# A change to a kernel

A Trainium2 kernel in raw Bass for eight cores. Each change is traced through the code before it is run; then its result is given, and at the end why.

## The inputs

From the reference program:

~~~python
D_MODEL = 1024
BATCH = 8
SEQ = 2048
DEPTH = 2
DEC_BATCH = 128
DEC_SEQ = 1
A_WIDTH = D_MODEL * 3 // 8
A_DK = 64
A_DV = 64
A_HEADS = A_WIDTH // A_DK
B_WIDTH = D_MODEL * 3 // 8
B_DV = 64
B_HEADS = B_WIDTH // B_DV
B_DK = B_DV // 2
B_QK = B_HEADS * B_DK
GLA_RANK = 16
GLA_TAU = 16.0
C_WIDTH = D_MODEL - A_WIDTH - B_WIDTH
C_GROUP = 16
C_GROUPS = C_WIDTH // C_GROUP
C_STATE = 64
MIX_WIDTH = A_WIDTH + B_WIDTH + C_WIDTH
CHUNK = 64
NORM_EPS = 1e-6
IN_SIZES = (A_WIDTH, A_WIDTH, A_WIDTH, A_WIDTH, B_QK, B_QK, B_WIDTH, B_WIDTH, GLA_RANK, C_WIDTH, C_WIDTH)
IN_TOTAL = sum(IN_SIZES)
def setup_inputs(seed: int = 0) -> dict:
    key = jax.random.key(seed)
    ks = jax.random.split(key, 32)
    f32 = jnp.float32
    def nrm(k, shape, scale):
        return jax.random.normal(k, shape, f32) * scale
    log_dt = jax.random.uniform(ks[20], (DEPTH, C_GROUPS), f32,
                                minval=math.log(1e-3), maxval=math.log(1e-1))
    a_im = math.pi * jnp.arange(C_STATE, dtype=f32)
    return {
        'x_prompt': nrm(ks[0], (BATCH, SEQ, D_MODEL), 1.0),
        'x_sample': nrm(ks[1], (DEC_BATCH, DEC_SEQ, D_MODEL), 1.0),
        'state_hgrn': nrm(ks[2], (DEPTH, DEC_BATCH, A_HEADS, A_DK, A_DV), 0.5),
        'state_gla': nrm(ks[3], (DEPTH, DEC_BATCH, B_HEADS, B_DK, B_DV), 1.0),
        'state_s5_re': nrm(ks[4], (DEPTH, DEC_BATCH, C_GROUPS, C_STATE), 0.5),
        'state_s5_im': nrm(ks[5], (DEPTH, DEC_BATCH, C_GROUPS, C_STATE), 0.5),
        'norm_g': 1.0 + nrm(ks[6], (DEPTH, D_MODEL), 0.02),
        'w_in': nrm(ks[7], (DEPTH, D_MODEL, IN_TOTAL), D_MODEL ** -0.5),
        'hg_lb_logits': nrm(ks[8], (DEPTH, A_WIDTH), 0.5),
        'hg_norm_g': 1.0 + nrm(ks[9], (DEPTH, A_WIDTH), 0.02),
        'gla_w2': nrm(ks[10], (DEPTH, GLA_RANK, B_QK), GLA_RANK ** -0.5),
        'gla_b2': nrm(ks[11], (DEPTH, B_QK), 0.01),
        'gla_norm_g': 1.0 + nrm(ks[12], (DEPTH, B_WIDTH), 0.02),
        's5_A_re': -0.5 + nrm(ks[13], (DEPTH, C_GROUPS, C_STATE), 0.01),
        's5_A_im': a_im + nrm(ks[14], (DEPTH, C_GROUPS, C_STATE), 0.01),
        's5_B_re': nrm(ks[15], (DEPTH, C_GROUPS, C_STATE, C_GROUP), (2 * C_GROUP) ** -0.5),
        's5_B_im': nrm(ks[16], (DEPTH, C_GROUPS, C_STATE, C_GROUP), (2 * C_GROUP) ** -0.5),
        's5_C_re': nrm(ks[17], (DEPTH, C_GROUPS, C_GROUP, C_STATE), C_STATE ** -0.5),
        's5_C_im': nrm(ks[18], (DEPTH, C_GROUPS, C_GROUP, C_STATE), C_STATE ** -0.5),
        's5_D': nrm(ks[19], (DEPTH, C_WIDTH), 1.0),
        's5_log_dt': log_dt,
        's5_w_glu': nrm(ks[21], (DEPTH, C_WIDTH, C_WIDTH), C_WIDTH ** -0.5),
        's5_b_glu': nrm(ks[22], (DEPTH, C_WIDTH), 0.01),
        'w_out': nrm(ks[23], (DEPTH, MIX_WIDTH, D_MODEL), MIX_WIDTH ** -0.5),
        'final_norm_g': 1.0 + nrm(ks[24], (D_MODEL,), 0.02),
    }
~~~

## The kernel

This version passes the check below. Parts that the changes do not touch are left out, as marked.

~~~python
import math
import numpy as np
import ml_dtypes
from contextlib import ExitStack
import concourse.bass as bass
import concourse.mybir as mybir
from concourse.bass_utils import run_bass_kernel_spmd
F32 = mybir.dt.float32
BF16 = mybir.dt.bfloat16
I32 = mybir.dt.int32
AF = mybir.ActivationFunctionType
ALU = mybir.AluOpType
AX = mybir.AxisListType
NCORES = 8
D = 1024
INT = 3216
EPS = 1e-6
NT = 16
NP = NT // 2
NL = 2
# ... lines 21 to 64 left out
def pair_at(p):
    for l in range(NL):
        if NP * l <= p - BUBBLE * l < NP * (l + 1):
            return p - BUBBLE * l
    return None
# ... lines 70 to 94 left out
def build():
    nc = bass.Bass("TRN2", target_bir_lowering=False, dynamic_dma_scratch_size=8192)
    es = ExitStack()
    with es:
        NTOK = NT * 128
        NTOT = NT * NL
# ... lines 101 to 108 left out
        xsm = din("xsm", [16, D])
# ... lines 110 to 132 left out
        y0s = dint("y0s", [16, D])
# ... lines 134 to 179 left out
        X = b16("X", [128, 2, 8, 64])
# ... lines 181 to 183 left out
        TT = f32("TT", [128, 2112])
        th = X[:, :, :, :].rearrange("p r q n -> p (r q n)").bitcast(F32)
# ... lines 186 to 198 left out
        sx_in, sxb, sx = TT[0:16, 0:1024], TT[0:16, 1024:1536].bitcast(BF16), TT[0:16, 1024:2048]
# ... lines 200 to 235 left out
        dve_s = Steps(s["dve_s"], ["xs", "hk", "gz", "gq", "R0", "R1", "x1", "x1b", "R2", "R3", "ys", "R4", "R5", "R6", "R7", "ms0", "R8", "R9",
                                   "R10", "R11", "ms1", "oc", "ob0", "ob1", "mix", "r0", "r1"])
# ... lines 238 to 241 left out
        TAIL = (NP, NP)
        def tensor_program(pe):
# ... lines 244 to 310 left out
            def blk_T(T, n):
                P, c, a = T // 2, T % 2, BANK["T"][n]
                weights_ready(P, 24)
                pe.wait_ge(*freed["A%d" % a])
                for k in range(8):
                    i = pe.matmul(A[a][:, :], lhsT=hT[P % 2][:, k, c * 128:(c + 1) * 128], rhs=win[:, k, C_IA + 512 * n:C_IA + 512 * n + 512],
                                  start=(k == 0), stop=(k == 7))
                i.then_inc(s["T%d" % n], 1)
                freed["A%d" % a] = s["T%de" % n], T + 1
            def lg(P):
                pe.wait_ge(s["GLe"], 2 * P + 2)
                pe.wait_ge(s["w2l"], 16 * (P // NP + 1))
                pe.wait_ge(*freed["M"])
                for b in range(2):
                    i = pe.matmul(M[0:96, b * 256:(b + 1) * 256], lhsT=w2s[96:112, b * 96:(b + 1) * 96], rhs=rbT[96:112, :],
                                  tile_position=(96, 0))
                i.then_inc(s["lg"], 1)
                freed["M"] = s["lgx"], P + 1
# ... lines 329 to 405 left out
            def mix_transposes(T):
                pe.wait_ge(s["mix"], T + 1)
                pe.wait_ge(*freed["M"])
                for k in range(6):
                    i = pe.transpose(bf(M)[:, k * 128:(k + 1) * 128], mixb[:, k * 128:(k + 1) * 128], ident)
                i.then_inc(s["mxT"], 1)
                freed["M"] = s["mxe"], T + 1
# ... lines 413 to 422 left out
            def s5_out(Q, kc):
                pe.wait_ge(s["X"], Q + 1)
# ... lines 425 to 427 left out
                for r in range(4):
# ... lines 429 to 432 left out
                    for half in range(2):
                        for ri in range(2):
                            i = pe.matmul(o[:, half * 64:half * 64 + 64], lhsT=Cm[:, ri, q, 1 + 4 * half:5 + 4 * half, :].rearrange("p k e -> p (k e)"),
                                          rhs=X[:, ri, q, :], start=False, stop=(half == 1 and ri == 1))
# ... lines 437 to 446 left out
            def out_proj(T, n):
                a = "A%d" % BANK["o"][n] if T % 2 else "R%d" % n
                if n == 0:
                    weights_ready(T // 2, 30)
                    pe.wait_ge(s["mxe"], T + 1)
                    pe.wait_ge(s["oc"], T // 4 + 1)
                pe.wait_ge(*freed[a])
                for k in range(8):
                    w = mixT[:, T % NMT, k, :] if k < 6 else oc[:, k - 6, (T % 4) * 128:(T % 4 + 1) * 128]
                    i = pe.matmul(OB(T, n), lhsT=w, rhs=wout[:, k, n * 512:(n + 1) * 512], start=(k == 0), stop=(k == 7))
                i.then_inc(s["o%d" % n], 1)
                freed[a] = s["r%d" % n], T + 1
# ... lines 459 to 519 left out
                    for k in range(2):
                        i = pe.matmul(S[:, kc * 16:(kc + 1) * 16], lhsT=wgl[:, k, kc * 128:(kc + 1) * 128], rhs=ygs[:, k, :],
                                      start=(k == 0), stop=(k == 1))
                i.then_inc(*pe_s.up("gl"))
                freed["S"] = act_s.at("th", l)
            def sample_out(l):
                pe.wait_ge(*dve_s.at("mix", l))
                pe.wait_ge(*freed["A0"])
                for k in range(6):
                    i = pe.transpose(bf(A[0])[:, k * 16:(k + 1) * 16], sgs[:, k * 128:(k + 1) * 128], ident[0:16, 0:16])
                i.then_inc(*pe_s.up("mT"))
                freed["A0"] = act_s.at("mT", l)
                pe.wait_ge(*act_s.at("mT", l))
                pe.wait_ge(*dve_s.at("oc", l))
                for n in (0, 1):
                    pe.wait_ge(*freed["A%d" % n])
                    for k in range(8):
                        i = pe.matmul(A[n][0:16, :], lhsT=mTs[:, k, :], rhs=wout[:, k, n * 512:(n + 1) * 512], start=(k == 0), stop=(k == 7))
                    i.then_inc(*pe_s.up("o%d" % n))
                    freed["A%d" % n] = dve_s.at("r%d" % n, l)
            pe.wait_ge(s["ld_c"], 48)
            for i in range(-2, LAST + 1):
                Pm2, Pm1, P0, P1, P2 = (pair_at(i + d) for d in (-2, -1, 0, 1, 2))
                Qi = P0 // 2 if P0 is not None and P0 % 2 else None
                Qo = Pm1 // 2 if Pm1 is not None and Pm1 % 2 else None
                G = [i - pos(NP * l) for l in range(NL)]
                if Qo is not None:
                    s5_out(Qo, 0)
                    s5_out(Qo, 1)
                if P0 is not None:
                    blk_T(2 * P0, 0)
# ... lines 551 to 569 stand in the diff
                    att_H(2 * P0 + 1)
                    k_transposes(2 * P0 + 1)
                if P2 is not None:
                    x_transposes(2 * P2)
                if P1 is not None:
                    blocks_FA(P1)
                if Qo is not None:
                    s5_glu(Qo, 0)
                if P0 is not None:
                    for n in range(3):
                        blk_T(2 * P0 + 1, n)
                    att_G(2 * P0 + 1)
                    state(2 * P0 + 1)
                if Qo is not None:
                    s5_glu(Qo, 1)
                for l in range(NL):
                    if G[l] == 4:
                        sample_s5(l)
                if P1 is not None:
                    blocks_QA(P1)
                if P1 is not None:
                    blocks_ZU(P1)
                if P0 is not None:
                    mix_transposes(2 * P0)
                    out_H(2 * P0 + 1)
                    out_G(2 * P0 + 1)
                if P1 is not None:
                    lg(P1)
                for l in range(NL):
                    if G[l] == 2:
                        sample_x(l)
                    elif G[l] == 4:
                        sample_y(l)
                    elif G[l] == 6:
                        sample_glu(l)
                if Pm2 is not None:
                    for c in range(2):
                        for n in range(2):
                            out_proj(2 * Pm2 + c, n)
                if P2 is not None:
                    x_transposes(2 * P2 + 1)
                for l in range(NL):
                    if G[l] == 2:
                        sample_in(l)
                    if G[l] == 0:
                        tables_B(l)
                        tables_T(l)
                    elif G[l] == TAIL[l]:
                        sample_out(l)
        def scalar_program(a):
            own = Own(s["act_own"])
            def act(out, in_, func, **kw):
                return a.activation(out=out, in_=in_, func=func, **kw)
            def silu_set():
                a.preload_act_table_set("silu_and_others")
            def lnexp_set():
                a.preload_act_table_set("natural_log_exp_and_others")
            def tables_lb(l):
                a.wait_ge(*dve_p.at("dl", l))
                act(hs[:, 0:3], hs[:, 0:3], AF.Tanh, scale=0.5)
                act(c1h[:, :], c1h[:, :], AF.Tanh, scale=0.5).then_inc(*act_p.up("th"))
                lnexp_set()
                act(pv(l, "ldt"), pv(l, "ldt"), AF.Exp).then_inc(*act_p.up("dt"))
                a.wait_ge(*dve_p.at("c", l))
                act(lnc[:, :], c1[:, :], AF.Ln).then_inc(*act_p.up("lnc"))
            def tables_sin(l):
                s1, s2, sm = S1_, S2_, SM[l]
                silu_set()
                a.wait_ge(*dve_p.at("grid", l))
                act(s1[:, 0:520], g1_, AF.Abs)
                act(s1[:, 592:664], s1[:, 520:592], AF.Abs).then_inc(*own.up())
                act(FI[:, :, :].rearrange("p q n -> p (q n)"), g1_, AF.Sin)
                act(sm[:, 168:240], s1[:, 520:592], AF.Sin)
# ... lines 643 to 658 left out
            def square_x(T):
                a.wait_ge(s["ldx"], 16 * (T + 1))
                a.wait_ge(s["xT"], T)
                a.wait_ge(s["sqy"], max(0, T - T % 2 - NT - 8))
                act(xs[:, :], xin[:, :], AF.Square, accum_out=rs_x[:, 0:1]).then_inc(s["sqx"], 1)
# ... lines 664 to 673 left out
            def move_G(P, n):
# ... lines 675 to 678 left out
                if n:
                    a.wait_ge(s["lg"], P)
                    i = act(rbT[96:112, :], b[96:112, 0:256], AF.Copy)
                i.then_inc(s["GLe"], 1)
            def move_k(T):
                a.wait_ge(s["kTr"], T + 1)
                a.wait_ge(s["st"], T)
                act(kt[:, :], bf(M)[:, 0:576], AF.Copy).then_inc(s["kt"], 1)
# ... lines 687 to 700 left out
            def move_T(T, n):
# ... lines 702 to 704 left out
                if T == NT:
# ... lines 706 to 709 left out
                elif n == 1:
                    a.wait_ge(s["mix"], max(0, T - 1))
# ... lines 712 to 717 left out
            def square_o(T):
                a.wait_ge(s["oG"], T + 1)
                a.wait_ge(s["mix"], T)
                act(m1[:, :].rearrange("p (a b) -> p a b", a=2), o3(), AF.Square).then_inc(s["osq"], 1)
            def move_mix(T):
                a.wait_ge(s["mxT"], T + 1)
                a.wait_ge(s["o1"], max(0, T - NMT + 1))
                if T in (4, NT):
                    a.wait_ge(*dve_p.at("Gp", T // NT))
                    a.wait_ge(*pool_p.at("Cm", T // NT))
                act(mixT[:, T % NMT, :, :].rearrange("p k t -> p (k t)"), bf(M)[:, 0:768], AF.Copy).then_inc(s["mxe"], 1)
            def log_g(P):
                a.wait_ge(s["lg"], P + 1)
# ... lines 731 to 770 left out
            def square_y(T, nx):
                a.wait_ge(s["r1"], T + 1)
                a.wait_ge(s["r0"], T + 1)
                a.wait_ge(s["fin"], max(0, T - NT - 1))
                a.wait_ge(s["xT"], nx)
                a.wait_ge(s["sqy"], T - NT)
                act(xs[:, :], xr[T % 2][:, :], AF.Square, accum_out=rs_f[:, T % 2, 0:1]).then_inc(s["sqy"], 1)
            def sample_sq(l):
                a.wait_ge(s["ld_xs"], 16 * (2 * l + 1))
                act(sxb, sx_in, AF.Square, accum_out=ssm[0:16, 0:1]).then_inc(*act_s.up("sq"))
            def sample_hT(l):
                a.wait_ge(*pe_s.at("xT", l))
                act(hTs[:, :, :].rearrange("p k t -> p (k t)"), bf(A[0])[:, 0:128], AF.Copy).then_inc(*act_s.up("hT"))
# ... lines 784 to 816 left out
            def sample_gelu(l):
                a.wait_ge(*dve_s.at("ys", l))
                act(ygs[:, :, :].rearrange("p k t -> p (k t)"), ysS.rearrange("p k t -> p (k t)"), AF.Gelu_apprx_tanh).then_inc(*act_s.up("yg"))
            def sample_tanh(l):
                a.wait_ge(*pe_s.at("gl", l))
                for kc in range(2):
                    i = act(thS[:, kc, :], S[:, kc * 16:(kc + 1) * 16], AF.Tanh, scale=0.5, bias=hbg[:, kc:kc + 1])
                i.then_inc(*act_s.up("th"))
            def sample_mT(l):
                a.wait_ge(*pe_s.at("mT", l))
                act(mTs[:, 0:6, :].rearrange("p k t -> p (k t)"), bf(A[0])[:, 0:96], AF.Copy).then_inc(*act_s.up("mT"))
            def sample_sq2(l):
                a.wait_ge(*dve_s.at("r1", l))
                act(TT[0:16, 0:512].bitcast(BF16), sx, AF.Square, accum_out=ssm[0:16, 0:1]).then_inc(s["ssq2"], 1)
            a.wait_ge(s["ld_c"], 48)
            for i in range(-2, LAST + 1):
                Pm2, Pm1, P0, P1, P2 = (pair_at(i + d) for d in (-2, -1, 0, 1, 2))
                Qo = Pm1 // 2 if Pm1 is not None and Pm1 % 2 else None
                G = [i - pos(NP * l) for l in range(NL)]
                if Qo is not None:
                    a.preload_act_table_set("gelu_apprx_tanh_and_others")
                    gelu(Qo, 0)
                    gelu(Qo, 1)
                    for l in range(NL):
                        if G[l] == 6:
                            sample_gelu(l)
                silu_set()
                if i == NP:
                    tables_lb(1)
                    silu_set()
# ... lines 847 to 857 stand in the diff
                    tables_lb(0)
                    silu_set()
                for l in range(NL):
                    if G[l] == 2:
                        sample_sq(l)
# ... lines 863 to 868 stand in the diff
                if P2 is not None:
                    move_hT(2 * P2)
                if P1 is not None:
                    tanh_f(P1, 0)
                    tanh_f(P1, 1)
                if Qo is not None:
                    tanh_glu(Qo, 0)
                if P0 is not None:
                    for n in range(3):
                        move_T(2 * P0 + 1, n)
                if Qo is not None:
                    tanh_glu(Qo, 1)
# ... lines 881 to 902 stand in the diff
                    tables_sin(0)
                lnexp_set()
# ... lines 905 to 910 stand in the diff
                    exps(P1)
                for l in range(NL):
                    if G[l] == 4:
                        sample_eG(l)
                if Pm2 is not None and Pm2 >= NP:
                    nx = NTOT if P2 is None else 2 * P2 + 2
                    square_y(2 * Pm2, nx)
                    square_y(2 * Pm2 + 1, nx)
                for l in range(NL):
                    if G[l] == 2:
                        silu_set()
                        sample_in(l)
                    if G[l] == 0:
                        move_tables(l)
                    elif G[l] == TAIL[l]:
                        sample_mT(l)
                        if l == NL - 1:
                            sample_sq2(l)
        def vector_program(v):
            own = Own(s["dve_own"])
            def serial(i):
                i.then_inc(*own.up())
                v.wait_ge(*own.now())
            def mul(out, x, y):
                return v.tensor_tensor(out=out, in0=x, in1=y, op=ALU.mult)
            def add(out, x, y):
                return v.tensor_tensor(out=out, in0=x, in1=y, op=ALU.add)
            def sub(out, x, y):
                return v.tensor_tensor(out=out, in0=x, in1=y, op=ALU.subtract)
            def scale(out, x, c):
# ... lines 941 to 1078 left out
            def scans(P):
# ... lines 1080 to 1082 left out
                serial(v.tensor_reduce(out=hs[:, :], in_=l3[:, :, 0:64], axis=AX.X, op=ALU.add))
# ... lines 1084 to 1086 left out
                serial(v.tensor_reduce(out=gs[:, :], in_=g3[:, :, 0:64], axis=AX.X, op=ALU.add))
# ... lines 1088 to 1100 left out
            def state_in(T):
# ... lines 1102 to 1105 left out
                if T % NT == 0:
# ... lines 1107 to 1145 left out
            def reduce_o(T):
                v.wait_ge(s["osq"], T + 1)
                v.wait_ge(s["rs"], T)
                v.tensor_reduce(out=rs_h[:, 0, :], in_=m1[:, :].rearrange("p (h v) -> p h v", h=12), axis=AX.X,
                                op=ALU.add).then_inc(s["ms"], 1)
            def mix(T):
                v.wait_ge(s["rs"], T + 1)
                v.wait_ge(s["mxT"], T)
                o4 = O[:, :].rearrange("p (a b) -> p a b", a=2)[:, :, 0:384].rearrange("p a (h v) -> p a h v", h=6)
                r3 = rs_h[:, 1, :].rearrange("p (a h) -> p a h", a=2)
                mul(m1[:, :].rearrange("p (a h v) -> p a h v", a=2, h=6), o4, bl(r3, 64)).then_inc(s["mx1"], 1)
                v.wait_ge(s["mx1"], T + 1)
                v.wait_ge(s["T2e"], T + 1)
                if T % NT == 0:
                    v.wait_ge(*pool_p.at("Cm", T // NT))
                mul(mixb[:, :], m1[:, :], sg[:, T % 2, :]).then_inc(s["mix"], 1)
            def s5_e(Q, ri):
# ... lines 1163 to 1165 left out
                if ri == 0:
                    if n == 0 and l:
                        v.wait_ge(s["ss_y"], 16)
                    elif n == 1:
                        v.wait_ge(s["scr"], 112 * (l + 1))
                    elif n > 1:
# ... lines 1172 to 1178 left out
            def s5_scan(Q):
# ... lines 1180 to 1198 left out
                sub(X[:, 0, :, :], TA[0].rearrange(q64, q=8), TB[0].rearrange(q64, q=8))
                add(X[:, 1, :, :], TA[1].rearrange(q64, q=8), TB[1].rearrange(q64, q=8)).then_inc(s["X"], 1)
# ... lines 1201 to 1218 left out
            def final(T):
                v.wait_ge(s["rsy"], T - NT + 1)
                serial(scale(rs_f[:, T % 2, 2:3], rs_f[:, T % 2, 1:2], D ** 0.5))
                stt(xr[T % 2][:, :], xr[T % 2][:, :], rs_f[:, T % 2, 2:3], gfr[:, :], ALU.mult, ALU.mult).then_inc(s["fin"], 1)
            def sample_xs(l):
                v.wait_ge(*pool_s.at("rstd", l))
                scale2(sxb, sx_in, ssm[0:16, 2:3], D ** 0.5).then_inc(*dve_s.up("xs"))
# ... lines 1226 to 1233 left out
            def sample_read(l, k):
# ... lines 1235 to 1237 left out
                v.tensor_reduce(out=o_, in_=KV[k % 2].rearrange("p (k v) -> p v k", k=8), axis=AX.X, op=ALU.add).then_inc(*dve_s.up("R%d" % k))
# ... lines 1239 to 1241 left out
                if part == (7, 3)[m]:
                    serial(mul(ob[:, 2, :], ob[:, m, :], ob[:, m, :]))
                    v.tensor_reduce(out=ssm[0:96, 3 + m:4 + m], in_=ob[:, 2, :], axis=AX.X, op=ALU.add).then_inc(*dve_s.up("ms%d" % m))
# ... lines 1245 to 1272 left out
            def sample_mix(l):
                v.wait_ge(s["ldo"], 32 * (l + 1))
                mul(sgs[:, :], so_, sgs[:, :]).then_inc(*dve_s.up("mix"))
            def sample_res(l):
                v.wait_ge(s["ld_xs"], 32 * (l + 1))
                for n in range(2):
                    v.wait_ge(*pe_s.at("o%d" % n, l))
                    x_ = sx[:, n * 512:(n + 1) * 512]
                    add(x_, x_, A[n][0:16, :]).then_inc(*dve_s.up("r%d" % n))
            def sample_final():
                v.wait_ge(s["rstd2"], 1)
                serial(scale(ssm[0:16, 7:8], ssm[0:16, 2:3], D ** 0.5))
                stt(sx, sx, ssm[0:16, 7:8], gfr[0:16, :], ALU.mult, ALU.mult).then_inc(s["yo"], 1)
            v.memset(zz[:, :], 0.0)
            v.memset(Cm[:, :, :, :, :].rearrange("p r q k e -> p (r q k e)"), 0.0).then_inc(s["init"], 1)
            v.memset(attH[64:128, :, :, 0:64], 0.0)
            v.memset(attG[64:128, :, :, 0:64], 0.0).then_inc(s["init"], 1)
            v.wait_ge(s["ld_c"], 48)
            v.wait_ge(s["init"], 2)
            for i in range(-2, LAST + 1):
                Pm2, Pm1, P0, P1 = (pair_at(i + d) for d in (-2, -1, 0, 1))
                Qi = P0 // 2 if P0 is not None and P0 % 2 else None
                Qo = Pm1 // 2 if Pm1 is not None and Pm1 % 2 else None
                G = [i - pos(NP * l) for l in range(NL)]
                if i == -2:
                    tables_lb(0)
                    tables_bias(0)
                    tables_EF(0)
                    scale_win(0, 0)
                    tables_F(0)
                    scale_win(0, 1)
                    tables_B(0)
                if i == -1:
                    scale_win(0, 2)
                    tables_G(0, 0)
                if i == NP:
                    tables_lb(1)
                    tables_EF(1)
# ... lines 1311 to 1316 stand in the diff
                    elif G[l] == 5:
                        sample_read(l, 5)
                    elif G[l] == 7:
                        sample_read(l, 11)
                if P0 is not None:
                    mask_H(2 * P0)
                if Qi is not None:
                    s5_e(Qi, 0)
                if P0 is not None:
                    mask_G(2 * P0)
                    state_out(2 * P0)
                if Qi is not None:
                    s5_e(Qi, 1)
                for l in range(NL):
                    if G[l] == 0 and l:
                        tables_G(l, 0)
                    if G[l] == 4:
                        sample_read(l, 0)
                    elif G[l] == 6:
                        sample_read(l, 6)
                if P0 is not None:
                    state_in(2 * P0 + 1)
                    mask_H(2 * P0 + 1)
                    reduce_o(2 * P0)
                for l in range(NL):
                    if G[l] == 0:
                        tables_G(l, 4)
                    elif G[l] == 4:
                        sample_read(l, 1)
                    elif G[l] == 6:
# ... lines 1347 to 1349 left out
                if P0 is not None:
                    mask_G(2 * P0 + 1)
                    state_out(2 * P0 + 1)
                    mix(2 * P0)
# ... lines 1354 to 1361 left out
                for l in range(NL):
                    if G[l] == 2:
                        sample_xs(l)
                    elif G[l] == 4:
                        sample_s5(l)
                        sample_read(l, 2)
                    elif G[l] == 6:
                        sample_read(l, 8)
                if Qi is not None:
                    s5_scan(Qi)
                if Pm2 is not None:
                    residual(2 * Pm2)
                for l in range(NL):
                    if G[l] == 4:
                        sample_read(l, 3)
                    elif G[l] == 6:
                        sample_read(l, 9)
                if P1 is not None:
                    scans(P1)
                for l in range(NL):
                    if G[l] == 4:
                        sample_ys(l)
                if Pm2 is not None:
                    residual(2 * Pm2 + 1)
                if i == NP:
                    tables_B(1)
                for l in range(NL):
                    if G[l] == 4:
                        sample_read(l, 4)
                    elif G[l] == 6:
# ... lines 1392 to 1398 stand in the diff
                for l in range(NL):
                    g = G[l]
                    if g == 3:
                        sample_keys(l)
                    elif g == 7:
                        sample_gate(l)
                        for m in range(2):
                            sample_norm(l, m)
                    elif g == TAIL[l]:
                        sample_mix(l)
                        sample_res(l)
                        if l == NL - 1:
                            sample_final()
                if i == 0:
                    scale_wout(0)
                if i == NP - 1:
                    scale_win(1, 0)
                    scale_win(1, 1)
                if i == NP + 2:
                    scale_wout(1)
        def gpsimd_program(p):
            own = Own(s["pool_own"])
            def serial(i):
                i.then_inc(*own.up())
                p.wait_ge(*own.now())
            def power(out, x, n):
                r, c = x.shape
                serial(p.tensor_scalar(out=x, in0=x, scalar1=n * EPS, scalar2=None, op0=ALU.add))
                return p.tensor_tensor(out=out, in0=x, in1=mhalf[0:r, 0:c], op=ALU.pow)
            def weights_in(l, c):
                p.wait_ge(s[("FA", "ZU", "T2")[c]], NT * l)
                if l:
                    p.wait_ge(*pe_s.at("UC", l - 1))
                c0_, c1_ = CHUNKS[c]
                for h in range(2):
                    p.dma_start(out=win[:, 4 * h:4 * h + 4, c0_:c1_], in_=w_in[l, :, 4 * h:4 * h + 4, c0_:c1_]).then_inc(s["win%d" % c], 16)
            def weights_out(l):
                p.wait_ge(s["o1"], NT * l)
                if l:
                    p.wait_ge(*pe_s.at("o1", l - 1))
                for h in range(2):
                    p.dma_start(out=wout[:, 4 * h:4 * h + 4, :], in_=w_out[l, :, 4 * h:4 * h + 4, :]).then_inc(s["wout"], 16)
            def weights_gate(l):
                p.wait_ge(s["lg"], NP * l)
                if l:
                    p.wait_ge(*pe_s.at("z", l - 1))
                p.dma_start(out=w2s[96:112, :], in_=w2[l, :, :]).then_inc(s["w2l"], 16)
            def weights_glu(l):
                p.wait_ge(s["gl"], 8 * l)
                if l:
                    p.wait_ge(*pe_s.at("gl", l - 1))
                p.dma_start(out=wgl[:, :, :].rearrange("p k e -> p (k e)"), in_=wglu[l, :, :]).then_inc(s["wgll"], 16)
            def tables_C(l):
                k8, k16 = "p (k q) -> p k q", "p (k q c) -> p k q c"
                p.wait_ge(*dve_p.at("pow", l))
                p.wait_ge(s["yq"], 8 * l)
                sm = SM[l]
                Pr3, Pi3 = sm[:, 96:168].rearrange(k8, k=9), sm[:, 168:240].rearrange(k8, k=9)
                nr3, ni3 = sm[:, 240:312].rearrange(k8, k=9), sm[:, 312:384].rearrange(k8, k=9)
                Cr, Ci = (pv(l, n).rearrange("p (q c) -> p q c", q=8) for n in ("Cr", "Ci"))
                a_, b_ = (t.rearrange(k16, k=3, q=8) for t in PT)
                sh = [128, 3, 8, 16]
                for k0 in (0, 3, 6):
                    for ri, (Pa, Xa, Pb, Xb) in enumerate(((Pr3, Cr, ni3, Ci), (nr3, Ci, ni3, Cr))):
                        p.tensor_tensor(out=a_, in0=Pa[:, k0:k0 + 3, :].unsqueeze(3).broadcast_to(sh), in1=Xa.unsqueeze(1).broadcast_to(sh),
                                        op=ALU.mult)
                        serial(p.tensor_tensor(out=b_, in0=Pb[:, k0:k0 + 3, :].unsqueeze(3).broadcast_to(sh),
                                               in1=Xb.unsqueeze(1).broadcast_to(sh), op=ALU.mult))
                        for h in range(2):
                            p_ = slice(64 * h, 64 * h + 64)
                            i = p.tensor_tensor(out=Cm[p_, ri, :, k0:k0 + 3, 16 * h:16 * h + 16].rearrange("p q k c -> p k q c"), in0=a_[p_], in1=b_[p_], op=ALU.add)
                        if (k0, ri) != (6, 1):
                            serial(i)
                i.then_inc(*pool_p.up("Cm"))
                p.wait_ge(*pool_p.at("Cm", l))
            def sample_state(l, k):
                m, part = SST[k]
                b = (bhH, bhG)[m]
                q_, v_, k_ = (1, 2, 3) if m == 0 else (1, 3, 2)
                S0 = TT[0:96, (k % 3) * 512:(k % 3 + 1) * 512]
                S03, K3 = (x.rearrange("p (k v) -> p k v", k=8) for x in (S0, KV[k % 2]))
                ks = slice(part * 8, part * 8 + 8)
                if k == 0:
                    p.wait_ge(*dve_s.at("gq", l))
                if k == 8:
                    p.wait_ge(*act_s.at("eG", l))
                if k > 1:
                    p.wait_ge(*dve_s.at("R%d" % (k - 2), l))
                if k % 6 == 0:
                    p.wait_ge(s["X"], 4 * l + 2 + k // 6)
# ... lines 1489 to 1503 left out
            def rstd_y(T):
                p.wait_ge(s["sqy"], T - NT + 1)
# ... lines 1506 to 1514 left out
            for i in range(-2, LAST + 1):
                Pm2, P0, P2 = (pair_at(i + d) for d in (-2, 0, 2))
# ... lines 1517 to 1531 left out
                if P2 is not None:
                    scale_x(2 * P2)
                for l in range(NL):
# ... lines 1535 to 1537 left out
                    elif G[l] in (4, 6):
# ... lines 1539 to 1544 left out
                if P2 is not None:
                    scale_x(2 * P2 + 1)
# ... lines 1547 to 1557 left out
                if i == NP:
                    p.wait_ge(s["ss_y"], 16)
# ... lines 1560 to 1562 left out
                if Pm2 is not None and Pm2 >= NP:
                    rstd_y(2 * Pm2)
                    rstd_y(2 * Pm2 + 1)
                for l in range(NL):
# ... lines 1567 to 1570 left out
                    elif G[l] == TAIL[l] and l == NL - 1:
# ... lines 1572 to 1574 left out
        def sync_program(sp):
# ... lines 1576 to 1579 left out
            def x_load(T):
                l = T // NT
                sp.wait_ge(s["xs"], T)
                if l:
                    sp.wait_ge(s["sty%d" % (T % 2)], 16 * ((T - NT) // 2 + 1))
                sp.dma_start(out=xin[:, :], in_=(y0 if l else xp)[(T % NT) * 128:(T % NT + 1) * 128, :]).then_inc(s["ldx"], 16)
            def r_load(T):
                l = T // NT
                sp.wait_ge(s["sty%d" % (T % 2)], 16 * (T // 2))
                sp.dma_start(out=xr[T % 2][:, :], in_=(y0 if l else xp)[(T % NT) * 128:(T % NT + 1) * 128, :]).then_inc(
                    s["ldr%d" % (T % 2)], 16)
            def y_store(T):
                if T >= NT:
                    sp.wait_ge(s["fin"], T - NT + 1)
                    dst = yp
                else:
                    sp.wait_ge(s["r1"], T + 1)
                    sp.wait_ge(s["r0"], T + 1)
                    dst = y0
                sp.dma_start(out=dst[(T % NT) * 128:(T % NT + 1) * 128, :], in_=xr[T % 2][:, :]).then_inc(s["sty%d" % (T % 2)], 16)
# ... lines 1600 to 1627 left out
                        sp.dma_start(out=yg[32 * r:32 * r + 32, :, :].rearrange("p k (h t n) -> p t (k h) n", h=2, t=4)[:, t],
                                     in_=y4[32 * t:32 * t + 32, r, :, :].rearrange("p k x -> p (k x)")).then_inc(s["y4"], 16)
            def state_load(l, k):
                m, part = SST[k]
                sp.wait_ge(s["X"], 4 * l + (2 if k < 6 else 3))
                if k > 2:
                    sp.wait_ge(*pool_s.at("P%d" % (k - 3), l))
                sp.wait_ge(s["stq%d" % (k % 3)], 16 * (4 * l + k // 3))
                sp.dma_start(out=TT[0:96, (k % 3) * 512:(k % 3 + 1) * 512],
                             in_=(st_hg, st_gl)[m][l, :, part * 512:(part + 1) * 512]).then_inc(s["ldq%d" % (k % 3)], 16)
            def state_store(l, k):
                m, part = SST[k]
                sp.wait_ge(*pool_s.at("S%d" % k, l))
                sp.dma_start(out=(hgs, gls)[m][l, :, part * 512:(part + 1) * 512],
                             in_=TT[0:96, (k % 3) * 512:(k % 3 + 1) * 512]).then_inc(s["stq%d" % (k % 3)], 16)
            def head_out(l, m):
                sp.wait_ge(*dve_s.at("ob%d" % m, l))
                sp.dma_start(out=scr_o[m, :, :], in_=ob[:, m, :]).then_inc(s["so"], 16)
            def head_in(l, m):
                sp.wait_ge(s["so"], 32 * (l + 1))
                sp.dma_start(out=so_[:, m * 384:(m + 1) * 384], in_=scr_o[m].rearrange("(b h) v -> b (h v)", h=6)).then_inc(s["ldo"], 16)
            sp.dma_start(out=cb[:, :], in_=cb_d[:, :]).then_inc(s["ld_c"], 16)
            sp.dma_start(out=cf[:, :], in_=cf_d[:, :]).then_inc(s["ld_c"], 16)
            sp.dma_start(out=ng[:, :], in_=normg[:, :]).then_inc(s["ld_c"], 16)
            params(0)
            for i in range(-2, LAST + 1):
                Pm2, Pm1, P0, P1, P2 = (pair_at(i + d) for d in (-2, -1, 0, 1, 2))
                G = [i - pos(NP * l) for l in range(NL)]
                if P2 is not None:
                    x_load(2 * P2)
                if i == NP - 1:
# ... lines 1659 to 1674 stand in the diff
                        sp.dma_start(out=sx, in_=(y0s if l else xsm)[:, :]).then_inc(s["ld_xs"], 16)
                for l in range(NL):
                    if G[l] in (4, 6):
                        state_store(l, 3 * G[l] - 12)
                        state_load(l, 3 * G[l] - 9)
                if P2 is not None:
                    x_load(2 * P2 + 1)
                for l in range(NL):
                    if G[l] in (4, 6):
                        for k in range(3 * G[l] - 11, 3 * G[l] - 9):
                            state_store(l, k)
# ... lines 1686 to 1696 stand in the diff
                            state_store(l, k)
                        if G[l] == 4:
                            sp.wait_ge(*dve_s.at("x1", l))
                            sp.dma_start(out=xfs[l, :, :], in_=x1[:, :, :, :].rearrange("p r q b -> p (r q b)")).then_inc(s["st_xs"], 16)
                    elif G[l] in (3, 5):
                        for k in range(3):
                            state_load(l, k + 3 * (G[l] - 3))
                    elif G[l] == 7:
                        head_out(l, 0)
                        head_out(l, 1)
                    elif G[l] == TAIL[l]:
                        if l == 0:
                            sp.wait_ge(*dve_s.at("r1", l))
                            sp.dma_start(out=y0s[:, :], in_=sx).then_inc(s["ss_y"], 16)
                        else:
                            sp.wait_ge(s["yo"], 1)
                            sp.dma_start(out=ysm[:, :], in_=sx).then_inc(s["ss_y"], 16)
                if P0 is not None and P0 % NP == NP - 1:
                    l = P0 // NP
                    sp.wait_ge(s["Sfin"], l + 1)
                    sp.dma_start(out=hgp[l].rearrange("(j a) k v -> (a k) j v", a=2), in_=SH[:, :, :]).then_inc(s["st_S"], 16)
# ... lines 1718 to 1723 stand in the diff
                sp.wait_ge(s["stq%d" % j], 16 * 4 * NL)
            sp.wait_ge(s["st_S"], 32 * NL)
            sp.wait_ge(s["st_xf"], 16 * NL)
            sp.wait_ge(s["st_xs"], 16 * NL)
            sp.wait_ge(s["ss_y"], 32)
        sync_program(nc.sync)
        gpsimd_program(nc.gpsimd)
        scalar_program(nc.scalar)
        vector_program(nc.vector)
        tensor_program(nc.tensor)
    return nc
_NC_CACHE = {}
def kernel(**inp):
    return kernel_impl(inp)
def states(x):
    b, n = x.shape[0], x.shape[-1]
    return x.reshape(b, 8, 2, 64, n).transpose(0, 2, 3, 1, 4).reshape(b, 128, 8, n)
def kernel_impl(inp):
    f32 = np.float32
    g = lambda k: np.ascontiguousarray(np.asarray(inp[k], dtype=f32))
    cf, cb = make_consts()
    if "nc" not in _NC_CACHE:
        _NC_CACHE["nc"] = build()
    nc = _NC_CACHE["nc"]
    x_prompt, x_sample = g("x_prompt"), g("x_sample")
    shg, sgl, sre, sim = g("state_hgrn"), g("state_gla"), g("state_s5_re"), g("state_s5_im")
    w_in = np.ascontiguousarray(g("w_in")[:, :, COLS].reshape(2, 8, 128, INT).transpose(0, 2, 1, 3))
    w_out = np.ascontiguousarray(g("w_out").reshape(2, 8, 128, D).transpose(0, 2, 1, 3))
    par = np.zeros((2, 128, NPAR), f32)
    def put(name, x, rows=128):
# ... lines 1754 to 1779 left out
    for c in range(NCORES):
# ... lines 1781 to 1783 left out
        m["xsm"] = np.ascontiguousarray(x_sample[sl, 0, :])
# ... lines 1785 to 1791 left out
    y_prompt = np.stack([R[c]["yp"] for c in range(NCORES)], 0).reshape(8, NT * 128, D)
# ... lines 1793 to 1803 left out
~~~

## The check

Each version is built for the chip and then run in the instruction-level simulator with its race detector on. The run must end, and the outputs must be finite and agree with the reference within bounds. A version can fail by a data race, a semaphore race, a deadlock, NaN or inf, wrong values, a read of memory that it has not written, or a refusal by the build. The simulator fills memory that was never written with NaN and refuses most reads of bytes that still belong to an earlier tile. The race detector takes semaphore waits and drains, with what follows from them, as order. Queue order serves between TensorE's matmuls and transposes, except in the row-tile case below; on another engine it does not order a compute instruction's write after an earlier compute instruction's read, whatever the distance. It also counts as data races, when nothing orders them, two engines on one PSUM bank and 32-partition quadrant, reads included; two matmuls from different row tiles of one tiling mode into one bank and quadrant; and two Pool instructions in which different Q7 cores both read or both write the same 16 partitions, the cores being counted from each operand's start partition. A wait on an engine's compute instruction covers its earlier compute instructions. Most reads of SBUF or PSUM bytes last written under another tensor's name are refused, padding included.

## Change 1, to the kernel above

~~~diff
--- before.py
+++ after.py
@@ -551,19 +551,18 @@
                     blk_T(2 * P0, 1)
                 if Qi is not None:
                     s5_in(Qi, 0)
-                if Pm1 is not None:
-                    mix_transposes(2 * Pm1 + 1)
                 if P0 is not None:
-                    blk_T(2 * P0, 2)
                     att_H(2 * P0)
                     k_transposes(2 * P0)
-                if P0 is not None:
+                    blk_T(2 * P0, 2)
                     att_G(2 * P0)
                     state(2 * P0)
                 if Qi is not None:
                     s5_in(Qi, 1)
                 if P1 is not None:
                     blocks_G(P1)
+                if Pm1 is not None:
+                    mix_transposes(2 * Pm1 + 1)
                 if P0 is not None:
                     out_H(2 * P0)
                     out_G(2 * P0)
@@ -847,11 +846,9 @@
                 if P0 is not None:
                     move_T(2 * P0, 0)
                     move_T(2 * P0, 1)
-                if Pm1 is not None:
-                    move_mix(2 * Pm1 + 1)
                 if P0 is not None:
+                    move_k(2 * P0)
                     move_T(2 * P0, 2)
-                    move_k(2 * P0)
                 if P2 is not None:
                     square_x(2 * P2)
                 if i == -2:
@@ -863,6 +860,8 @@
                 if P1 is not None:
                     move_G(P1, 0)
                     move_G(P1, 1)
+                if Pm1 is not None:
+                    move_mix(2 * Pm1 + 1)
                 if P0 is not None:
                     square_o(2 * P0)
                     move_k(2 * P0 + 1)
@@ -881,22 +880,16 @@
                 if i == NP:
                     tables_sin(1)
                     silu_set()
+                if P2 is not None:
+                    square_x(2 * P2 + 1)
                 if P1 is not None:
                     silu_q(P1, 0)
                     silu_q(P1, 1)
                 if P1 is not None:
                     move_ZU(P1, 0)
                     move_ZU(P1, 1)
-                if P0 is not None:
-                    move_mix(2 * P0)
-                if P0 is not None:
-                    square_o(2 * P0 + 1)
-                if P2 is not None:
-                    square_x(2 * P2 + 1)
-                for l in range(NL):
-                    if G[l] == 2:
-                        sample_hT(l)
-                    elif G[l] == 6:
+                for l in range(NL):
+                    if G[l] == 6:
                         sample_tanh(l)
                 if i == -2:
                     move_hT(2 * P2 + 1)
@@ -905,6 +898,12 @@
                 if P1 is not None:
                     log_f(P1)
                     log_g(P1)
+                if P0 is not None:
+                    move_mix(2 * P0)
+                    square_o(2 * P0 + 1)
+                for l in range(NL):
+                    if G[l] == 2:
+                        sample_hT(l)
                 if P2 is not None and i > -2:
                     move_hT(2 * P2 + 1)
                 if P1 is not None:
@@ -1311,6 +1310,8 @@
                 if P0 is not None:
                     qk_tilde(P0)
                     state_in(2 * P0)
+                if Pm1 is not None:
+                    mix(2 * Pm1 + 1)
                 for l in range(NL):
                     if G[l] == 1:
                         tables_D(l)
@@ -1392,7 +1393,6 @@
                         sample_read(l, 10)
                 if P0 is not None:
                     reduce_o(2 * P0 + 1)
-                    mix(2 * P0 + 1)
                 if Pm2 is not None and Pm2 >= NP:
                     final(2 * Pm2)
                     final(2 * Pm2 + 1)
@@ -1659,16 +1659,15 @@
                     params(1)
                 if Pm1 is not None and Pm1 % 2:
                     y_back(Pm1 // 2)
+                Pm3 = pair_at(i - 3)
+                if Pm3 is not None:
+                    y_store(2 * Pm3)
+                    y_store(2 * Pm3 + 1)
                 if Pm2 is not None:
                     r_load(2 * Pm2)
                     r_load(2 * Pm2 + 1)
                 for l in range(NL):
-                    if G[l] == 2:
-                        sp.wait_ge(s["X"], 4 * l + 1)
-                        if l:
-                            sp.wait_ge(s["ss_y"], 16)
-                        sp.dma_start(out=sx_in, in_=(y0s if l else xsm)[:, :]).then_inc(s["ld_xs"], 16)
-                    elif G[l] == TAIL[l]:
+                    if G[l] == TAIL[l]:
                         sp.wait_ge(s["X"], 4 * l + 4)
                         head_in(l, 0)
                         head_in(l, 1)
@@ -1686,11 +1685,13 @@
                             state_load(l, k + 3)
                 if P1 is not None and P1 % 2:
                     u_out(P1 // 2)
-                if Pm2 is not None:
-                    y_store(2 * Pm2)
-                    y_store(2 * Pm2 + 1)
-                for l in range(NL):
-                    if G[l] == 2:
+                for l in range(NL):
+                    if G[l] == 1:
+                        sp.wait_ge(s["X"], 4 * l + 1)
+                        if l:
+                            sp.wait_ge(s["ss_y"], 16)
+                        sp.dma_start(out=sx_in, in_=(y0s if l else xsm)[:, :]).then_inc(s["ld_xs"], 16)
+                    elif G[l] == 2:
                         sample_out(l)
                     elif G[l] in (4, 6):
                         for k in range(3 * G[l] - 9, 3 * G[l] - 6):
@@ -1718,6 +1719,8 @@
                     sp.dma_start(out=glp[l].rearrange("(b a) k v -> (a k) b v", a=3), in_=SG[:, :, :]).then_inc(s["st_S"], 16)
                     sp.wait_ge(s["cw"], 4 * l + 4)
                     sp.dma_start(out=xfp[l, :, :], in_=cw[:, :, :].rearrange("p r q -> p (r q)")).then_inc(s["st_xf"], 16)
+            y_store(NTOT - 2)
+            y_store(NTOT - 1)
             for j in range(2):
                 sp.wait_ge(s["sty%d" % j], 16 * NTOT // 2)
             for j in range(3):
~~~

### Trace

1. The diff, hunk by hunk.
 - PE hunk: `mix_transposes(2 * Pm1 + 1)` moves from before `blk_T(2 * P0, 2)` to after `blocks_G(P1)`; `blk_T(2 * P0, 2)` moves behind `k_transposes(2 * P0)`. It touches PSUM M, the block banks, and `mxT`, `T2`.
 - ACT hunk 1: `move_mix(2 * Pm1 + 1)` leaves its early place; `move_k(2 * P0)` goes before `move_T(2 * P0, 2)`. It touches M, kt, sg.
 - ACT hunk 2: `move_mix(2 * Pm1 + 1)` lands after `move_G(P1, 1)`. It touches M, mixT, `mxe`.
 - ACT hunk 3: `square_x(2 * P2 + 1)` moves up; `move_mix(2 * P0)`, `square_o(2 * P0 + 1)` and `sample_hT` leave. It touches xs, m1, M, O, A0.
 - ACT hunk 4: those three land after `log_g(P1)`.
 - DVE hunks 1 and 2: `mix(2 * P0 + 1)` leaves the end of its iteration and runs as `mix(2 * Pm1 + 1)` after the next `state_in(2 * P0)`. It touches O, m1, mixb, `mx1`, `mix`.
 - SP hunks: `y_store` moves to `Pm3`, ahead of `r_load`, with the last two stores after the loop; the `sx_in` load moves from G = 2 to a later place in G = 1. They touch xr, y0/yp, `sty0`/`sty1`, TT, `ld_xs`.

2. PE hunk, bank M. `mix_transposes` does `pe.wait_ge(*freed["M"])` and leaves `freed["M"] = s["mxe"], T + 1`. The dictionary follows emission order, so the wait values are rebuilt for the new order. The printed users of M in a middle iteration are now k_transposes(2P0) (its output is read by `bf(M)[:, 0:576]` in `move_k`), mix_transposes(2P0-1), k_transposes(2P0+1), mix_transposes(2P0), lg(P1). The question is whether ACT, which drains M, empties it in this same order.

3. ACT order in the first half. New queue order: move_T(2P0, 0), move_T(2P0, 1), move_k(2P0), move_T(2P0, 2), square_x(2P2), move_G(P1, 0), move_G(P1, 1), move_mix(2P0-1), square_o(2P0), move_k(2P0+1). Draining of M goes k(2P0), mix(2P0-1), k(2P0+1), which matches PE. The T2 block follows k_transposes on PE and move_T(.., 2) follows move_k on ACT, so these agree too. The body of `k_transposes` is left out, so its own wait is not read here.

4. ACT order in the second half. PE emits, with these lines unchanged:
 `mix_transposes(2 * P0)`, `out_H(2 * P0 + 1)`, `out_G(2 * P0 + 1)`, then `lg(P1)`.
 ACT now emits `log_f(P1)`, `log_g(P1)`, and only then `move_mix(2 * P0)`, `square_o(2 * P0 + 1)`. Before the change move_mix(2P0) stood ahead of log_g(P1). So M is filled in the order mix(2P0), lg(P1) and drained in the order lg(P1), mix(2P0). Does a wait tie these?

5. The waits of that pair.
 - `lg(P)`: `pe.wait_ge(*freed["M"])`, then matmuls into `M[0:96, ...]`, then `i.then_inc(s["lg"], 1)`.
 - The value of `freed["M"]` there was left by mix_transposes(2P0): `s["mxe"], 2P0 + 1`. Only out_H and out_G stand between. Their bodies are left out; their result is the O that `mix` and `square_o` read.
 - `mxe` rises only in `move_mix`: `.then_inc(s["mxe"], 1)`.
 - `log_g(P)` opens with `a.wait_ge(s["lg"], P + 1)`.
 Thus ACT at log_g(P1) needs lg(P1), which needs move_mix(2P0), which sits behind log_g(P1) on ACT. The Trainium skill's PSUM page calls ScalarE's queue strict FIFO, so the later activation cannot pass the earlier wait.

6. First trips by hand.
 - i = -2: `pair_at(-2 + 2)` = 0, so P2 = 0 and P0 = P1 = None. No lg, no mix.
 - i = -1: P1 = 0, P0 = None. lg(0) waits on the initial value of `freed["M"]`, lg becomes 1, and log_g(0) waits lg >= 1 and passes. `freed["M"] = s["lgx"], 1`.
 - i = 0: P0 = 0, P1 = 1, P2 = 2 and Pm1 = None (NP = 8, so pairs 0 to 7 belong to layer 0). PE runs k_transposes(0), k_transposes(1), then mix_transposes(0), which leaves ("mxe", 1). lg(1) waits mxe >= 1. ACT has run no move_mix: the one for `Pm1` is skipped. ACT reaches log_g(1) and waits lg >= 2, while lg = 1. mxe stays 0 and lg stays 1.

7. Can a count already be ahead and save it? mxe gets exactly one increment per T, in T order: 2P0 before this point, against the required 2P0 + 1. In a middle trip, P0 = 3, mxe is 6 after move_mix(5), and lg(4) wants 7. At the last pair of the kernel P1 is None, so no lg follows there; the cycle has closed long before. lg gets one increment per P: 1 at i = 0 against the required 2. Neither wait has slack.

8. Does i = 0 get far enough to reach the cycle, or does something stop first? `square_x(2 * P2 + 1)` moved up waits `xT` for T = 2P2 + 1, which x_transposes(2P2), emitted earlier on PE, supplies; no stall is printed. At i = -2 it needs xT >= 1, and x_transposes(0) precedes it. The xs write order also holds through the printed `s["xT"], T` wait.

9. DVE hunks. For T = 2P0 - 1, `mix` waits rs >= T + 1 and mxT >= T. reduce_o(T) stays at the end of the previous iteration and feeds rs. mxT >= T comes from mix_transposes(T - 1) in the previous iteration. square_o(2P0) waits `s["mix"]` >= 2P0 before it overwrites m1, which covers the delayed mix. sg[T % 2] is guarded by move_T's `max(0, T - 1)`: move_T(T + 2) needs mix >= T + 1. At i = 0, Pm1 is None and nothing runs. No fault is seen here on printed lines; the waits of `state_in` are left out.

10. SP hunks. r_load(2Pm2) needs `sty0` >= 16·Pm2, and the stores of pair Pm3 = Pm2 - 1 stand just before it, making 16·Pm2. The final two stores precede the closing `sty` waits of 16·NTOT/2, and the count of stores per slot is unchanged. The sx_in load at G = 1 waits `X` >= 4l + 1; other users of those TT bytes are partly in left-out lines, so an overlap there is not settled. That first matters in iteration 1, after the stall of step 6.

11. Weighing. The circular wait in iteration 0 holds on every schedule: ACT at log_g(1) for lg >= 2, PE at lg(1) for mxe >= 1, with move_mix(0) behind ACT's wait. The unsettled TT load could only count later. The run is forecast to stop in a deadlock in iteration 0.

Verdict before the run: it deadlocks (chance of passing: 3 in 100).

### Result

The version deadlocked.

~~~text
DeadlockException: Deadlock detected!
simulate(): machine quiescent with 5 timeline(s) still parked — deadlock:
  Core 0: ACT waits for PE, PE waits for ACT.
  Core 0: ACT is stuck at I-1757 (EventSemaphore, just before kernel.py:621): lg (Sem147) is 1 and must be >= 2. PE I-6875 (Matmult, kernel.py:325) would add 1, but comes 2 instructions after I-6873, where PE is stuck; 14 more instructions would add to it.
  Core 0: PE is stuck at I-6873 (EventSemaphore, just before kernel.py:325): mxe (Sem201) is 0 and must be >= 1. ACT I-1765 (Activation, kernel.py:621) would add 1, but comes 8 instructions after I-1757, where ACT is stuck; 31 more instructions would add to it.
  Core 0: SP is stuck at I-79 (EventSemaphore, just before kernel.py:1585): xs (Sem110) is 6 and must be >= 7. PL I-900 (TensorScalarPtr, kernel.py:1498) would add 1, but comes 10 instructions after I-890, where PL is stuck; 25 more instructions would add to it.
  Core 0: PL is stuck at I-890 (EventSemaphore, just before kernel.py:1426): ms (Sem162) is 1 and must be >= 2. DVE I-3933 (TensorReduce, kernel.py:1148) would add 1, but comes 8 instructions after I-3925, where DVE is stuck; 30 more instructions would add to it.
  Core 0: DVE is stuck at I-3925 (EventSemaphore, just before kernel.py:1086): lgp (Sem183) is 1 and must be >= 2. ACT I-1762 (Activation, kernel.py:621) would add 1, but comes 5 instructions after I-1757, where ACT is stuck; 14 more instructions would add to it.
~~~

## Trying a fix

Steps 4 to 6 found it: ACT at `lg` >= 2 is `log_g(1)`, PE at `mxe` >= 1 is `lg(1)`. `move_mix(2 * P0)` must drain M before `log_g(P1)`, and before `sample_tanh` too, whose `sample_glu` follows `lg(P1)` on PE at G = 6.

~~~diff
--- before.py
+++ after.py
@@ -889,4 +889,6 @@
                     move_ZU(P1, 0)
                     move_ZU(P1, 1)
+                if P0 is not None:
+                    move_mix(2 * P0)
                 for l in range(NL):
                     if G[l] == 6:
@@ -900,5 +902,4 @@
                     log_g(P1)
                 if P0 is not None:
-                    move_mix(2 * P0)
                     square_o(2 * P0 + 1)
                 for l in range(NL):
~~~

M is again drained in PE's order: `mix_transposes(2 * P0)`, then `lg(P1)`. The place before `sample_tanh` also avoids a second circular wait at G = 6; `square_o`, `sample_hT` and the other moves stay delayed. No count changes. The main risk is a fault that the deadlock hid: the `sx_in` load at G = 1 may overlap TT users in left-out lines, and the delayed `mix` or `y_store` may meet an unseen wait. Chance of passing: 66 in 100.

The patched version gave wrong values.

~~~text
output 0 (8, 2048, 1024): relative error 3.787e-02 (under 2e-2 is asked for); farthest at (3, 1543, 30): -0.8090635538101196 for 0.5120577812194824
output 1 (128, 1, 1024): relative error 6.800e-02 (under 2e-2 is asked for); farthest at (102, 0, 240): 1.1873538494110107 for 1.6266200542449951
output 2 (2, 8, 6, 64, 64): relative error 4.426e-03 (under 2e-2 is asked for); farthest at (0, 2, 0, 57, 3): 1.2925509214401245 for 1.3109384775161743
output 3 (2, 8, 6, 32, 64): relative error 5.606e-03 (under 2e-2 is asked for); farthest at (1, 6, 1, 13, 26): -2.1588847637176514 for -2.27750563621521
output 4 (2, 8, 16, 64): relative error 3.511e+00 (under 2e-2 is asked for); farthest at (1, 3, 2, 0): -25.63934326171875 for -0.10107782483100891
output 5 (2, 8, 16, 64): relative error 3.716e+00 (under 2e-2 is asked for); farthest at (1, 3, 2, 0): -22.314533233642578 for 0.08008900284767151
[cut]
~~~

### A second try, on top of the first

The deadlock is gone, so the first cause was right; a fault that it hid now shows. Outputs 4 and 5 are farthest off in layer 1, at 3.511 and 3.716, while outputs 2 and 3 stay near 5e-3; that points at layer 1's S5 tables. The change defers `mix(2 * P0 + 1)` to the next iteration. At i = NP = 8, `mix(15)` then runs after `tables_lb(1)` and `tables_EF(1)`, where it used to end i = 7. It writes `m1` and `mixb`, which likely share bytes with the tables' scratch. ACT's `move_mix(15)` waits for it through `mxT` and stands before `tables_sin(1)`, so the overwrite is ordered and no race shows. A repair has to run `mix(15)` before those tables; other iterations keep the deferral.

~~~diff
--- before.py
+++ after.py
@@ -1307,4 +1307,5 @@
                     tables_G(0, 0)
                 if i == NP:
+                    mix(2 * Pm1 + 1)
                     tables_lb(1)
                     tables_EF(1)
@@ -1312,5 +1313,5 @@
                     qk_tilde(P0)
                     state_in(2 * P0)
-                if Pm1 is not None:
+                if Pm1 is not None and i != NP:
                     mix(2 * Pm1 + 1)
                 for l in range(NL):
~~~

Tile 15 is mixed once, before layer 1's tables, as in the passing kernel; its `rs`, `mxT` and `T2e` counts come from iteration 7, so no new stall is expected. Every `mix` count stays. The main risk is that the shared bytes are inferred: the earlier `sx_in` load into TT, or a table buffer in left-out lines, may be the real source of the wrong values. Chance of passing: 66 in 100.

The patched version passed the check.

The run confirms both edits together: no deadlock, right values. The first edit was also run alone: it ended the deadlock and left wrong values. The second was run only on top of it, and the patched version was not run on a chip. The deadlock is cured. That `mix(15)` overwrote table scratch rests on left-out lines; the pass supports it but does not show which bytes. `move_mix(2 * P0)` loses its delay behind `log_g(P1)`, and tile 15's `mix` its place behind `tables_lb(1)` and `tables_EF(1)`. "used to end i = 7": `sample_gate(0)` still followed it.

## Why change 1 failed

The deciding rule comes from the code: two in-order engines that pass one bank between them must fill and drain it in one order, or each wait needs an increment placed behind the other wait. Before the change ACT had `move_mix(2 * P0)` ahead of `log_g(P1)`, in PE's order. The Trainium skill's PSUM page states strict FIFO for the ScalarE queue and in-order MATMULs, so a chip would hang too; this is not run there.

The second fault has another rule. Deferring work to the next trip also carries it past whatever that trip runs first. Waits that put an overwrite in order keep the race detector quiet but do not keep the values, so here only the comparison with the reference shows it. Before the change, the program order on DVE had tile 15's `mix` done before the tables of layer 1 began. Which bytes the two share is likely, not read, since the buffers' declarations are left out.

The trace in hindsight. Steps 4 to 6 decided the first stop, with the right iteration and all four values. Step 8's reading that nothing stops earlier agrees with the message.

Step 9 followed the waits of the deferred `mix` but not its new place behind `tables_lb(1)` and `tables_EF(1)` at i = NP. The wrong values of the first try, and the pass once that place was restored, point there. Step 7 looked at the last pair of the kernel; the last pair of layer 0 was the one to follow as well.

Step 2 listed k_transposes as an M user through `move_k`; its body is left out, as are the waits of `state_in` and of `out_H` and `out_G`. Step 10 left the TT overlap of the moved `sx_in` load open. The patched version keeps that load at G = 1 and passed, so no fault was found there in the simulator.

To carry over. When the drains of a shared PSUM bank are reordered on one engine, compare the fill order on PE with the new drain order, and follow each `freed` value to the instruction that increments it. When work is deferred to the next iteration, also check what the trips at a layer's border run ahead of it.
